# Transformer block with dilated attention, gated convolution and gated feed-forward

A Trainium2 kernel in Tile, and a series of changes to it. Each change is traced through the code, then its result is given.

The kernel normalises the input rows, transposes them into eight column chunks and keeps each as a high part and a remainder in F32R, so that a product is three TensorE matmuls. Seven-product block multiplication handles most of the first GLU and gate weights and the up projection; `weave` interleaves its steps under a manual schedule. Attention runs over three dilation groups of four heads, with partial outputs and softmax statistics spilled to DRAM, while VectorE works through the 31 convolution taps. Weights come in on the sync queue, many of them through three "wr" slots and seven "wh" and "wl" slots, and the large activations rotate through 32 "d" slots of 4,096 bytes per partition. Tile derives the semaphore waits from each tile's accesses and gives a slot on only when the last access to its holder is done.

## The inputs

The reference program's inputs, by name, type and shape:

~~~text
x: float32 [1, 1024, 1024]
w_in: float32 [1, 1024, 8704]
b_gate: float32 [1, 2048]
rel_bias: float32 [32, 12]
w_attn_out: float32 [1, 512, 1024]
conv_dw_w: float32 [1, 31, 1024]
conv_dw_b: float32 [1, 1024]
conv_ln_g: float32 [1, 1024]
conv_ln_b: float32 [1, 1024]
conv_pw_w: float32 [1, 1024, 1024]
w_out: float32 [1, 1024, 1024]
norm_mix_pre: float32 [1, 1024]
norm_mix_post: float32 [1, 1024]
norm_ffn_pre: float32 [1, 1024]
norm_ffn_post: float32 [1, 1024]
w_up: float32 [1, 1024, 5632]
ffn_conv_w: float32 [1, 3, 5632]
ffn_conv_b: float32 [1, 5632]
w_down: float32 [1, 2816, 1024]
~~~

## The kernel

This version passes the check below. Parts that the changes do not touch are left out, as marked.

~~~python
import math
from contextlib import ExitStack
import numpy as np
import concourse.bass as bass
import concourse.tile as tile
from concourse import mybir
from concourse.masks import make_identity
from concourse._compat import with_exitstack
F32 = mybir.dt.float32
F32R = mybir.dt.float32r
I32 = mybir.dt.int32
AF = mybir.ActivationFunctionType
ALU = mybir.AluOpType
AX = mybir.AxisListType
P = 128
S = 1024
D = 1024
KC = D // P
NT = S // P
NH = 4
HD = 128
DFF = 2816
NF = DFF // P
TAPS = 31
RMS_EPS = 1e-6
LN_EPS = 1e-5
MASK = 1e30
LAG = 2000
QSCALE = HD ** -0.5
DILATION = (1, 4, 16)
BW = (384, 384, 256)
BOFF = (0, 384, 768)
BCOLS = 1024
def t5_bucket(dist):
    dist = np.asarray(dist)
    d = np.maximum(dist, 1).astype(np.float32)
    large = 16 + (np.log(d / np.float32(16)) / np.float32(math.log(2048 / 16)) * np.float32(16)).astype(np.int32)
    return np.where(dist < 16, dist, np.minimum(large, 31))
# ... lines 39 to 54 left out
def score_tiles(g):
    out = []
    for n in range(NT):
        first = n == 0 if g == 0 else n % 2 == 0 if g == 1 else True
        if first:
            out.append((n * P, P, P if g < 2 else 0))
        else:
            out.append(((n - 1) * P, 2 * P, 0))
    return out
@with_exitstack
def trunk_kernel(ctx: ExitStack, tc: tile.TileContext, a, out):
    nc = tc.nc
    PSUM = bass.MemoryType.PSUM
    const = ctx.enter_context(tc.tile_pool(name="const", bufs=1))
    wpool = ctx.enter_context(tc.tile_pool(name="wpool", bufs=1))
    dpool = ctx.enter_context(tc.tile_pool(name="dpool", bufs=32))
    psum = ctx.enter_context(tc.tile_pool(name="psum", bufs=1, space=PSUM))
    dram = ctx.enter_context(tc.tile_pool(name="dram", bufs=1, space=bass.MemoryType.DRAM))
    def pp_tile():
        return psum.tile([P, S], F32, tag="pp", name="pp", bufs=2)
    banks = [0]
    def ps_tile(shape=(P, 512), tag=None):
        if tag is None:
            tag = ("ps", "pt", "ps", "po")[banks[0] % 4]
            banks[0] += 1
        return psum.tile(list(shape), F32, tag=tag, name=tag, bufs=2 if tag == "ps" else 1)
    n_tiles = [0]
    def dt(dtype=F32, shape=(P, S)):
        n_tiles[0] += 1
        return dpool.tile(list(shape), dtype, tag="d", name=f"d{n_tiles[0]}", uniquify=True)
    def f(ap):
        return ap.bitcast(F32)
    ident = const.tile([P, P], F32, name="ident")
    make_identity(nc, ident)
    mix_g = const.tile([P, KC], F32, name="mix_g")
    ffn_g = const.tile([P, KC], F32, name="ffn_g")
    conv_w = const.tile([P, KC, TAPS], F32, name="conv_w")
    conv_b = const.tile([P, KC], F32, name="conv_b")
    gate_b = const.tile([P, 2 * KC], F32, name="gate_b")
    ffn_w = const.tile([P, 2 * NF, 3], F32, name="ffn_w")
    ffn_b = const.tile([P, 2 * NF], F32, name="ffn_b")
    def small_loads():
        nc.gpsimd.dma_start(ffn_g, a["ffn_g"])
        nc.gpsimd.dma_start(conv_w, a["conv_w"])
        nc.gpsimd.dma_start(conv_b, a["conv_b"])
        nc.gpsimd.dma_start(gate_b, a["gate_b"])
        nc.gpsimd.dma_start(ffn_w, a["ffn_w"])
        nc.gpsimd.dma_start(ffn_b, a["ffn_b"])
    def rsqrt_of(ss, scale, eps, pool, tag, n=1):
        h = pool.tile([P, n], F32, tag=f"{tag}h", name=f"{tag}h", bufs=2)
        y = pool.tile([P, n], F32, tag=f"{tag}y", name=f"{tag}y", bufs=2)
        t = pool.tile([P, n], F32, tag=f"{tag}t", name=f"{tag}t", bufs=2)
# ... lines 107 to 119 left out
    def transposed(rows, parts, gain, tag=None):
        n = len(rows)
        for k in range(KC):
            pt = ps_tile((P, n, P), tag)
            for t in range(n):
                nc.tensor.transpose(pt[:, t, :], rows[t][:, k * P:(k + 1) * P], ident)
            pt = pt.rearrange("p a b -> p (a b)")
            hi, lo = parts(k)
            nc.scalar.activation(hi, pt, AF.Copy, scale=gain[:, k:k + 1])
            nc.vector.scalar_tensor_tensor(lo, pt, gain[:, k:k + 1], f(hi), op0=ALU.mult, op1=ALU.subtract)
    def split(raw, shape, pool, tag, bufs):
        hi = pool.tile(list(shape), F32R, tag=f"{tag}h", name=f"{tag}h", bufs=bufs)
        lo = pool.tile(list(shape), F32R, tag=f"{tag}l", name=f"{tag}l", bufs=bufs)
        nc.scalar.copy(hi, raw)
        nc.vector.tensor_sub(lo, raw, f(hi))
        return hi, lo
    def load_pair(src, groups):
        res = []
        for g in range(groups):
            raw = wpool.tile([P, 2, 256], F32, tag="wr", name="wr", bufs=3)
            nc.sync.dma_start(raw, src[g])
            res.append(split(raw, (P, 2, 256), wpool, "w", 7))
        return res
    def load_v(g, k):
        raw = wpool.tile([P, NH * HD], F32, tag="wr", name="wr", bufs=3)
        nc.sync.dma_start(raw, a["w_v"][g, k])
        return split(raw, (P, NH * HD), wpool, "w", 7)
    def mm3(ps, lh, ll, rh, rl, first, last):
        nc.tensor.matmul(ps, lh, rh, start=first, stop=False)
        nc.tensor.matmul(ps, lh, rl, start=False, stop=False)
        nc.tensor.matmul(ps, ll, rh, start=False, stop=last)
    def project(w, c, x, ps, halves=(0, 1)):
        nk = 2 * len(w)
        cs = slice(c * P, c * P + P)
        for h in halves:
            for k in range(nk):
                wh, wl = w[k // 2]
                xh, xl = x(k, h)
                mm3(ps[:, h * 512:h * 512 + 512], wh[:, k % 2, cs], wl[:, k % 2, cs], xh, xl, k == 0, k == nk - 1)
    def wsplit(raw):
        return split(raw, (P, 512), wpool, "w", 7)
    WEIGHT = {"P1": "a11", "P2": "a12", "P3": "s4", "P4": "a22", "P5": "s1", "P6": "s2", "P7": "s3"}
    OPERAND = {"P1": "B11", "P2": "B21", "P3": "B22", "P4": "T4", "P5": "T1", "P6": "T2", "P7": "T3"}
    AT = {"P1": 2, "P5": 4, "P2": 7, "P6": 8, "P7": 10, "P3": 12, "P4": 13}
    RAWS = ("a11", "a12", "a21", "a22")
    AHEAD = 5
    LO, HI = slice(0, 512), slice(512, 1024)
    def product(ps, w, X, x, first, last, open_=False):
        for k in range(4):
            cs = slice(k * P, k * P + P)
            xh, xl = X[x, k]
            for n, (wp, xp) in enumerate(((w[0], xh), (w[0], xl), (w[1], xh))):
                nc.tensor.matmul(ps, wp[:, cs], xp, start=first and k == 0 and n == 0,
                                 stop=last and k == 3 and n == 2, skip_group_check=open_)
    class Seven:
        raws = {}
        def __init__(self, src, X, j):
            self.src, self.X, self.j = src, X, j
            self.t = {}
        def load(self, name, q):
            self.t[name] = self.raws[name]()
            nc.sync.dma_start(self.t[name], self.src[q])
        def sum_(self, name, op, a, b):
            self.t[name] = self.sum_tile()
            getattr(nc.gpsimd, op)(self.t[name], self.t[a], self.t[b])
        def split(self, p):
            self.t[p] = wsplit(self.t[WEIGHT[p]])
        def multiply(self, p):
            if p == "P1":
                self.b1, self.b2 = [ps_tile(tag=tag) for tag in (("ps", "ps"), ("pt", "po"))[self.n % 2]]
            b = self.b1 if p in ("P1", "P2", "P3") else self.b2
            product(b, self.t[p], self.X, OPERAND[p], p in ("P1", "P5"), False, True)
        def take(self, p):
            if p == "P5":
                self.gate = self.out_tile()
                nc.scalar.copy(self.gate[:, HI], self.b2)
                nc.scalar.copy(self.b2, self.b1)
            elif p == "P2":
                nc.scalar.copy(self.gate[:, LO], self.b1)
            elif p == "P6":
                nc.scalar.copy(self.b1, self.b2)
            elif p == "P7":
                self.val = self.out_tile()
# ... lines 203 to 205 left out
            elif p == "P4":
                nc.scalar.copy(self.val[:, LO], self.b2)
        def steps(self):
            yield from ((AT[p], 0, lambda p=p: self.multiply(p)) for p in AT)
            yield from ((AT[p] - AHEAD, 2, lambda p=p: self.split(p)) for p in AT)
            yield from ((AT[p], 5, lambda p=p: self.take(p)) for p in AT)
            for at, name, q in ((-5, "a21", 2), (-5, "a22", 3), (-5, "a11", 0), (0, "a12", 1), (5, "a22", 3)):
                yield at, 1, lambda name=name, q=q: self.load(name, q)
            for at, *args in ((-3, "s1", "tensor_add", "a21", "a22"), (-2, "s3", "tensor_sub", "a11", "a21"),
                              (-1, "s2", "tensor_sub", "s1", "a11"), (3, "s4", "tensor_sub", "a12", "s2")):
                yield at, 3, lambda args=args: self.sum_(*args)
            for at, what in self.after():
                yield at, 4, what
    def weave(pairs, sum_tile, extra=()):
        todo = list((at, rank, -1, what) for at, rank, what in extra)
        for n, pair in enumerate(pairs):
            pair.n, pair.sum_tile = n, sum_tile
            todo += [(7 * n + at, rank, n, what) for at, rank, what in pair.steps()]
        with tc.manual_schedule():
            for *_, what in sorted(todo, key=lambda x: x[:3]):
                what()
    with ExitStack() as mix:
        hTh, hTl = [], []
        def full(xh, xl):
            return lambda k, h: (xh[k][:, h * 512:h * 512 + 512], xl[k][:, h * 512:h * 512 + 512])
        h_in = full(hTh, hTl)
        convn = dram.tile([S, D], F32, name="convn")
        oscr = dram.tile([S, 3, NH, HD], F32, name="oscr")
        mscr = dram.tile([S, 3, NH, 2], F32, name="mscr")
        sigc = dram.tile([KC, P, S], F32, name="sigc")
        vscr = dram.tile([12, BCOLS], F32, name="vscr")
        bscr = dram.tile([12, P, BW[0]], F32, name="bscr")
        cinscr = dram.tile([KC, P, S], F32, name="cinscr")
        def conv_taps(m, cin, acc):
            yield lambda: nc.vector.tensor_scalar(acc, cin[:, 0:S], conv_w[:, m, 0:1], conv_b[:, m:m + 1],
                                                  op0=ALU.mult, op1=ALU.add)
            for k in range(1, TAPS):
                yield lambda k=k: nc.vector.scalar_tensor_tensor(acc, cin[:, k:k + S], conv_w[:, m, k:k + 1], acc,
                                                                 op0=ALU.mult, op1=ALU.add)
        def conv_half(nat, acc, q, tag=None):
            pt = ps_tile((P, 4, P), "pt") if tag is None else pp_tile()[:, 0:512].rearrange("p (a b) -> p a b", b=P)
            for k in range(4):
                nc.tensor.transpose(pt[:, k, :], acc[:, (4 * q + k) * P:(4 * q + k + 1) * P], ident)
            nc.scalar.copy(nat[:, q * 512:(q + 1) * 512], pt.rearrange("p a b -> p (a b)"))
        def conv_store(m, nat):
            nc.gpsimd.dma_start(
                convn.rearrange("(n p) (m c) -> p n m c", p=P, c=P)[:, :, m, :],
                nat[:, 0:S].rearrange("p (n c) -> p n c", c=P))
        with tc.tile_pool(name="pre", bufs=1) as pre:
            def raw_tile():
                return pre.tile([P, 512], F32, tag="wq", name="wq", bufs=2)
            def early_tile():
                return wpool.tile([P, 512], F32, tag="wr", name="wr", bufs=3)
            def u_tile():
                return pre.tile([P, S], F32, tag="u", name="u", bufs=4)
            def cin_tile():
                return pre.tile([P, TAPS - 1 + S], F32, tag="cin", name="cin", bufs=2)
            xt = [dt() for _ in range(NT)]
            for i in range(4):
                nc.sync.dma_start(xt[i], a["x"][i * P:(i + 1) * P, :])
            nc.scalar.dma_start(mix_g, a["mix_g"])
            early = [early_tile()]
            nc.gpsimd.tensor_copy(early[0][0:1, 0:1], xt[3][0:1, 0:1])
            for i in range(4, 8):
                nc.gpsimd.dma_start(xt[i], a["x"][i * P:(i + 1) * P, :])
            small_loads()
            hTh += [dt(F32R) for _ in range(KC)]
            hTl += [dt(F32R) for _ in range(KC)]
            def norm_rows(T0, n):
                rows = xt[T0:T0 + n]
                ss = pre.tile([P, 4], F32, tag="ss", name="ss", bufs=2)
                for t in range(n):
                    sq = dt()
                    nc.scalar.activation(sq, rows[t], AF.Square, accum_out=ss[:, t:t + 1])
                r = rsqrt_of(ss[:, :n], 1.0 / D, RMS_EPS, pre, f"rx{n}", n)
                for t in range(n):
                    if n == 4 and t >= 2:
                        nc.scalar.mul(rows[t], rows[t], r[:, t:t + 1])
                    else:
                        nc.vector.tensor_scalar(rows[t], rows[t], r[:, t:t + 1], None, op0=ALU.mult)
                return rows
            for T0, n in ((0, 2), (2, 2)):
                ts = slice(T0 * P, (T0 + n) * P)
                transposed(norm_rows(T0, n), lambda k: (hTh[k][:, ts], hTl[k][:, ts]), mix_g)
            X = {}
            for k in range(KC):
                for b, h in (("B11", LO), ("B12", HI)) if k < 4 else (("B21", LO), ("B22", HI)):
                    X[b, k % 4] = (hTh[k][:, h], hTl[k][:, h])
            cins = [cin_tile() for _ in range(2)]
            kept = {}
            def glu_plain(h):
                for j in range(2):
                    if j == 0:
                        both = pp_tile()
                        pss = [both[:, LO], both[:, HI]]
                    else:
                        pss = [ps_tile(tag=tag) for tag in (("ps", "ps"), ("pt", "po"))[h]]
                    for c, ps in enumerate(pss):
                        for kh in range(2):
                            key = j, 2 * c + kh
                            if h == 0 or key not in kept:
                                raw = early.pop() if early else early_tile()
                                nc.sync.dma_start(raw, a["w_glu"][key])
                                w = wsplit(raw)
                                if len(kept) < 6:
                                    kept[key] = w
                            else:
                                w = kept[key]
                            product(ps, w, X, ("B11", "B21", "B12", "B22")[2 * h + kh], kh == 0, kh == 1)
                    cs = slice(TAPS - 1 + h * 512, TAPS - 1 + (h + 1) * 512)
                    nc.scalar.activation(cins[j][:, cs], pss[0], AF.Sigmoid)
                    nc.vector.tensor_mul(cins[j][:, cs], pss[1], cins[j][:, cs])
            for cin in cins:
                nc.gpsimd.memset(cin[:, 0:TAPS - 1], 0.0)
            glu_plain(0)
            rows = norm_rows(4, 4)
            def parts(x, hi, lo):
                nc.scalar.copy(hi, x)
                nc.vector.tensor_sub(lo, x, f(hi))
            wide = [u_tile() for _ in range(4)]
            for k in range(4):
                for n, tag in enumerate(("pt", "po")):
# ... lines 328 to 334 left out
            def operand(name, k, x):
                t = dt(F32R, (P, 2, 512))
                parts(x, t[:, 0], t[:, 1])
                X[name, k] = (t[:, 0], t[:, 1])
# ... lines 339 to 357 left out
            class Mix(Seven):
                raws = {"a11": raw_tile, "a12": raw_tile, "a21": early_tile, "a22": early_tile}
                out_tile = staticmethod(u_tile)
            class Glu(Mix):
                def after(self):
                    g = lambda: self.gate
                    return ((13, lambda: nc.scalar.activation(g(), g(), AF.Sigmoid)),
                            (14, lambda: nc.vector.tensor_mul(g(), g(), self.val)),
                            (15, lambda: nc.gpsimd.dma_start(cinscr[self.j], g())))
            class Gates(Mix):
                def open_(self, x, m):
                    nc.scalar.activation(x, x, AF.Sigmoid, bias=gate_b[:, KC + m:KC + m + 1])
                def after(self):
                    m = 2 * self.j
                    return ((13, lambda: self.open_(self.gate, m)),
                            (14, lambda: nc.gpsimd.dma_start(sigc[m], self.gate)),
                            (14, lambda: self.open_(self.val, m + 1)),
                            (15, lambda: nc.gpsimd.dma_start(sigc[m + 1], self.val)))
            extra = []
            acc = [None]
            def conv_start():
                acc[0] = pre.tile([P, S], F32, tag="acc", name="acc", bufs=1)
# ... lines 380 to 387 left out
            weave([Glu(a["w_glu"][m], X, m) for m in range(2, KC)] + [Gates(a["w_gc"][m], X, m) for m in range(4)],
                  lambda: pre.tile([P, 512], F32, tag="ws", name="ws", bufs=4), extra)
        with tc.tile_pool(name="att", bufs=1) as att:
            relb = att.tile([33, 12], F32, name="relb")
            sel = att.tile([33, BCOLS], F32, tag="cin", name="sel", bufs=2)
            vrow = att.tile([12, BCOLS], F32, tag="cin", name="vrow", bufs=2)
# ... lines 394 to 401 left out
            for g in range(3):
                nc.gpsimd.dma_start(
                    bscr[4 * g:4 * g + 4, :, :BW[g]],
                    vscr[4 * g:4 * g + 4, BOFF[g]:BOFF[g] + BW[g]].unsqueeze(1).to_broadcast((4, P, BW[g])))
            ready = []
            def conv(m):
                cin = att.tile([P, TAPS - 1 + S], F32, tag="cin", name="cin", bufs=2)
                acc = att.tile([P, S], F32, tag="acc", name="acc", bufs=2)
                nc.gpsimd.memset(cin[:, 0:TAPS - 1], 0.0)
                nc.gpsimd.dma_start(cin[:, TAPS - 1:], cinscr[m])
                with tc.high_priority(offset=-LAG):
                    for tap in conv_taps(m, cin, acc):
                        tap()
                ready.append((m, cin, acc))
            def conv_out():
                m, nat, acc = ready.pop(0)
                for q in range(2):
                    conv_half(nat, acc, q)
                conv_store(m, nat)
            def perm(ap, g):
                if g == 0:
                    return ap
                r = 4 if g == 1 else 8
                return ap.rearrange("p (i r) -> p r i", r=r)
            def blocks(ap, g):
                if g == 0:
                    return ap
                r = 4 if g == 1 else 8
                return ap.rearrange("p (r i) -> p r i", r=r)
            def values_of(g):
                vt = [dt(F32R, (P, NH, 2, HD)) for _ in range(NT)]
                st = 1 if g == 0 else 4 if g == 1 else 8
                for half in range(2):
                    pv = [pp_tile() for _ in range(2)]
                    for k in range(KC):
                        wh, wl = load_v(g, k)
                        for t4 in range(4):
                            T = half * 4 + t4
                            o = T * P if g == 0 else (T % 2) * 512 + T // 2 if g == 1 else T
                            ps = pv[t4 // 2][:, (t4 % 2) * 512:(t4 % 2) * 512 + 512]
                            sl = slice(o, o + (P - 1) * st + 1, st)
                            nc.tensor.matmul(ps, hTh[k][:, sl], wh, start=k == 0, stop=False)
                            nc.tensor.matmul(ps, hTh[k][:, sl], wl, start=False, stop=False)
                            nc.tensor.matmul(ps, hTl[k][:, sl], wh, start=False, stop=k == KC - 1)
                    for t4 in range(4):
                        src = pv[t4 // 2][:, (t4 % 2) * 512:(t4 % 2) * 512 + 512].rearrange("p (j c) -> p j c", c=HD)
                        dst = vt[half * 4 + t4]
                        tag = ("sn", "pe")[t4 % 2]
                        raw = att.tile([P, 2, 256], F32, tag=tag, name=tag, bufs=2)
                        raw = raw.rearrange("p a (b c) -> p (a b) c", c=HD)
                        nc.scalar.copy(raw, src)
                        nc.scalar.copy(dst[:, :, 0, :], raw)
                        nc.vector.tensor_sub(dst[:, :, 1, :], raw, f(dst[:, :, 0, :]))
                return vt
            def head(g, j, vt, n_out):
                bt = att.tile([P, 256], F32, tag="bias", name="bias", bufs=2)
                bw = 256 if g < 2 else 128
                nc.gpsimd.dma_start(
                    bt[:, 0:bw],
                    bass.AP(tensor=bscr.tensor, offset=bscr[4 * g + j, 0, P - 1].offset,
                            ap=[[BW[0] - 1, P], [1, bw]]))
                w = load_pair(a["w_qk"][g * NH + j], 4)
                pq, pk = pp_tile(), pp_tile()
                qh, ql, kh, kl = (dt(F32R) for _ in range(4))
                project(w, 0, h_in, pq)
                nc.scalar.activation(blocks(qh, g), perm(pq, g), AF.Copy, scale=-QSCALE)
                nc.vector.scalar_tensor_tensor(blocks(ql, g), perm(pq, g), -QSCALE, blocks(f(qh), g),
                                               op0=ALU.mult, op1=ALU.subtract)
                project(w, 1, h_in, pk)
                nc.scalar.copy(blocks(kh, g), perm(pk, g))
                nc.vector.tensor_sub(blocks(kl, g), perm(pk, g), blocks(f(kh), g))
                for _ in range(n_out):
                    conv_out()
                core(g, j, bt, (qh, ql, kh, kl), vt)
            def core(g, j, bt, qk, vt):
                tiles = score_tiles(g)
                steps = list(range(0, NT, 2))
                ost = att.tile([P, NT, HD], F32, tag="ost", name="ost", bufs=2)
                ml = att.tile([P, NT, 2], F32, tag="ml", name="ml", bufs=2)
                def scores(T2):
                    qh, ql, kh, kl = qk
                    ps = ps_tile((P, 2, 256), "ps")
                    for t in range(2):
                        k0, nk, b0 = tiles[T2 + t]
                        qs = slice((T2 + t) * P, (T2 + t + 1) * P)
                        ks = slice(k0, k0 + nk)
                        mm3(ps[:, t, :nk], qh[:, qs], ql[:, qs], kh[:, ks], kl[:, ks], True, True)
                    return ps
                def softmax(T2, ps):
                    sn = att.tile([P, 2, 256], F32, tag="sn", name="sn", bufs=2)
                    pe = att.tile([P, 2, 256], F32, tag="pe", name="pe", bufs=2)
                    for t in range(2):
                        k0, nk, b0 = tiles[T2 + t]
                        nc.vector.tensor_tensor_reduce(
                            out=sn[:, t, :nk], in0=ps[:, t, :nk], in1=bt[:, b0:b0 + nk], scale=1.0,
                            scalar=3e38, op0=ALU.add, op1=ALU.min, accum_out=ml[:, T2 + t, 0:1])
                        nc.scalar.activation(pe[:, t, :nk], sn[:, t, :nk], AF.Exp, bias=ml[:, T2 + t, 0:1],
                                             scale=-1.0, accum_out=ml[:, T2 + t, 1:2])
                    return pe
                def values(T2, pe):
                    idx = [(t, b) for t in range(2) for b in range(tiles[T2 + t][1] // P)]
                    n = len(idx)
                    pt = ps_tile((P, 4, P), "pt")
                    for i, (t, b) in enumerate(idx):
                        nc.tensor.transpose(pt[:, i, :], pe[:, t, b * P:(b + 1) * P], ident)
                    th = att.tile([P, 4, P], F32R, tag="th", name="th", bufs=2)
                    tl = att.tile([P, 4, P], F32R, tag="tl", name="tl", bufs=2)
                    nc.scalar.copy(th[:, :n, :], pt[:, :n, :])
                    nc.vector.tensor_sub(tl[:, :n, :], pt[:, :n, :], f(th[:, :n, :]))
                    po = ps_tile((P, 2, 2 * HD), "po")
                    for i, (t, b) in enumerate(idx):
                        kb = tiles[T2 + t][0] // P + b
                        vk = vt[kb][:, j]
                        last = b == tiles[T2 + t][1] // P - 1
                        nc.tensor.matmul(po[:, t, :], th[:, i, :], vk.rearrange("p a c -> p (a c)"),
                                         start=b == 0, stop=False)
                        nc.tensor.matmul(po[:, t, 0:HD], tl[:, i, :], vk[:, 0, :], start=False, stop=last)
                    o = ost[:, T2:T2 + 2, :]
                    nc.scalar.copy(o, po[:, :, 0:HD])
                    nc.vector.tensor_add(o, po[:, :, HD:], o)
                    if T2 == NT - 2:
                        spill()
                def spill():
                    for scr, src in ((oscr, ost), (mscr, ml)):
                        if g == 0:
                            dst = scr.rearrange("(n q) g j e -> q n g j e", q=P)[:, :, g, j, :]
                            nc.gpsimd.dma_start(dst, src)
                        elif g == 1:
                            dst = scr.rearrange("(n q r) g j e -> q r n g j e", n=2, r=4)
                            for r in range(4):
                                nc.gpsimd.dma_start(dst[:, r, :, g, j, :], src[:, 2 * r:2 * r + 2, :])
                        else:
                            dst = scr.rearrange("(q b) g j e -> q b g j e", b=8)[:, :, g, j, :]
                            nc.gpsimd.dma_start(dst, src)
                ps = [scores(st) for st in steps[:2]]
                pe = softmax(steps[0], ps[0])
                for i, st in enumerate(steps):
                    if i + 2 < len(steps):
                        ps.append(scores(steps[i + 2]))
                    nxt = softmax(steps[i + 1], ps[i + 1]) if i + 1 < len(steps) else None
                    values(st, pe)
                    pe = nxt
            convs = {(0, 1): [2], (0, 3): [3], (1, 1): [4], (1, 3): [5], (2, 0): [6], (2, 2): [7]}
            for g in range(3):
                vt = values_of(g)
                for j in range(NH):
                    head(g, j, vt, len(ready) if (g, j) in ((0, 3), (1, 1), (1, 3), (2, 0), (2, 2)) else 0)
                    for m in convs.get((g, j), ()):
                        conv(m)
            ga = {}
            def gates(mp):
                w = load_pair(a["w_gate"][mp], 4)
                for c in range(2):
                    m = 2 * mp + c
                    pg = pp_tile()
                    project(w, c, h_in, pg)
                    ga[m] = dt()
                    nc.scalar.activation(ga[m], pg, AF.Sigmoid, bias=gate_b[:, m:m + 1])
            while ready:
                conv_out()
            mls = att.tile([P, NT, 3, NH, 2], F32, tag="bias", name="mls", bufs=2)
            beta = const.tile([P, NT, 3, NH], F32, name="beta")
            wsum = att.tile([P, NT, NH], F32, name="wsum")
            def weights():
                nc.gpsimd.dma_start(mls, mscr.rearrange("(n q) g j e -> q n g j e", q=P))
                nm, l = mls[:, :, :, :, 0], mls[:, :, :, :, 1]
                nc.vector.tensor_tensor(wsum, nm[:, :, 0], nm[:, :, 1], op=ALU.min)
                nc.vector.tensor_tensor(wsum, wsum, nm[:, :, 2], op=ALU.min)
                for g in range(3):
                    nc.vector.tensor_sub(beta[:, :, g], wsum, nm[:, :, g])
                nc.scalar.activation(beta, beta, AF.Exp)
                for g in range(3):
                    nc.vector.tensor_mul(l[:, :, g], l[:, :, g], beta[:, :, g])
                nc.vector.tensor_add(wsum, l[:, :, 0], l[:, :, 1])
                nc.vector.tensor_add(wsum, wsum, l[:, :, 2])
                nc.vector.reciprocal(wsum, wsum)
                for g in range(3):
                    nc.vector.tensor_mul(beta[:, :, g], beta[:, :, g], wsum)
            weights()
            for mp in range(2):
                gates(mp)
        with tc.tile_pool(name="mid", bufs=1) as mid:
            ln_g = mid.tile([P, KC], F32, name="ln_g")
            ln_b = mid.tile([P, KC], F32, name="ln_b")
            nc.scalar.dma_start(ln_g, a["ln_g"])
            nc.scalar.dma_start(ln_b, a["ln_b"])
            def nat_tile():
                return mid.tile([P, S], F32, tag="nat", name="nat", bufs=5)
            aTh, aTl = [], []
            def merge(n):
                if not aTh:
                    aTh.extend(dt(F32R) for _ in range(NH))
                    aTl.extend(dt(F32R) for _ in range(NH))
                ld = mid.tile([P, 3, NH, HD], F32, tag="ld", name="ld", bufs=2)
                nc.sync.dma_start(ld, oscr[n * P:(n + 1) * P])
                for g in range(3):
                    nc.vector.tensor_mul(ld[:, g], ld[:, g], beta[:, n, g].unsqueeze(2).to_broadcast((P, NH, HD)))
                nc.vector.tensor_add(ld[:, 0], ld[:, 0], ld[:, 1])
                nc.vector.tensor_add(ld[:, 0], ld[:, 0], ld[:, 2])
                pt = ps_tile((P, 4, P))
                for j in range(NH):
                    nc.tensor.transpose(pt[:, j, :], ld[:, 0, j, :], ident)
                cs = slice(n * P, (n + 1) * P)
                for j in range(NH):
                    nc.scalar.copy(aTh[j][:, cs], pt[:, j, :])
                    nc.vector.tensor_sub(aTl[j][:, cs], pt[:, j, :], f(aTh[j][:, cs]))
            for n in range(NT):
                if n % 4 == 0:
                    gates(2 + n // 4)
                merge(n)
            cT = {}
            def norm_half(h):
                nat = []
                for t in range(4 * h, 4 * h + 4):
                    x = nat_tile()
                    nc.sync.dma_start(x, convn[t * P:(t + 1) * P, :])
                    st = mid.tile([P, 2, 6], F32, tag="st", name="st", bufs=2)
                    mv = mid.tile([P, 2], F32, tag="mv", name="mv", bufs=2)
                    for q in range(2):
                        nc.vector.bn_stats(st[:, q, :], x[:, q * 512:(q + 1) * 512])
                    nc.vector.bn_aggr(mv, st)
                    r = rsqrt_of(mv[:, 1:2], 1.0, LN_EPS, mid, "ln")
                    nc.vector.tensor_scalar(x, x, mv[:, 0:1], r, op0=ALU.subtract, op1=ALU.mult)
                    nat.append(x)
                for k in range(KC):
                    pt = ps_tile((P, 4, P))
                    for t in range(4):
                        nc.tensor.transpose(pt[:, t, :], nat[t][:, k * P:(k + 1) * P], ident)
                    s = mid.tile([P, 512], F32, tag="s", name="s", bufs=2)
                    nc.scalar.activation(s, pt.rearrange("p a b -> p (a b)"), AF.Silu,
                                         scale=ln_g[:, k:k + 1], bias=ln_b[:, k:k + 1])
                    cT[k, h] = dt(F32R, (P, 2, 512))
                    nc.scalar.copy(cT[k, h][:, 0], s)
                    nc.vector.tensor_sub(cT[k, h][:, 1], s, f(cT[k, h][:, 0]))
            def y_a(mp):
                w = load_pair(a["w_attn_out"][mp], 2)
                for c in range(2):
                    py = pp_tile()
                    project(w, c, full(aTh, aTl), py)
                    nc.vector.tensor_mul(ga[2 * mp + c], py, ga[2 * mp + c])
            y_a(0)
            norm_half(0)
# ... lines 644 to 647 left out
            mT = {}
            for mp in range(4):
                w = load_pair(a["conv_pw"][mp], 4)
                for c in range(2):
                    m = 2 * mp + c
                    gc = nat_tile()
                    nc.sync.dma_start(gc, sigc[m])
                    py = pp_tile()
                    project(w, c, lambda k, h: (cT[k, h][:, 0], cT[k, h][:, 1]), py)
                    for h in range(2):
# ... lines 658 to 660 left out
                        nc.vector.tensor_add(gc[:, ts], gc[:, ts], ga[m][:, ts])
                        nc.scalar.copy(mT[m, h][:, 0], gc[:, ts])
                        nc.vector.tensor_sub(mT[m, h][:, 1], gc[:, ts], f(mT[m, h][:, 0]))
        x2s = dram.tile([S, D], F32, name="x2s")
        h2T, X = {}, {}
        tok = ctx.enter_context(tc.tile_pool(name="tok", bufs=1))
        def u_tile():
            return tok.tile([P, S], F32, tag="u", name="u", bufs=6)
        with tc.tile_pool(name="res", bufs=1) as res:
            post = res.tile([P, D], F32, name="post")
            nc.scalar.dma_start(post, a["norm_mix_post"].to_broadcast((P, D)))
            wo = {}
            for q in range(2):
                for k in range(KC):
                    raw = wpool.tile([P, 512], F32, tag="wr", name="wr", bufs=3)
                    nc.sync.dma_start(raw, a["w_out"][k * P:(k + 1) * P, q * 512:(q + 1) * 512])
                    if q == 0 and k < 7:
                        wo[k, q] = split(raw, (P, 512), wpool, "w", 7)
                    else:
                        t = dt(F32R, (P, 2, 512))
                        nc.scalar.copy(t[:, 0], raw)
                        nc.vector.tensor_sub(t[:, 1], raw, f(t[:, 0]))
                        wo[k, q] = (t[:, 0], t[:, 1])
            def nat2(tag, bufs):
                return res.tile([P, D], F32, tag=tag, name=tag, bufs=bufs)
            for h in range(2):
                h2 = []
                for t in range(4):
                    T = 4 * h + t
                    xr = nat2("xr", 2)
                    nc.sync.dma_start(xr, a["x"][T * P:(T + 1) * P, :])
                    po = pp_tile()
                    ts = slice(t * P, (t + 1) * P)
# ... lines 694 to 698 left out
                    ss = res.tile([P, 4], F32, tag="ss", name="ss", bufs=2)
# ... lines 700 to 722 left out
        def parts(x):
            t = dt(F32R, (P, 2, 512))
            nc.scalar.copy(t[:, 0], x)
            nc.vector.tensor_sub(t[:, 1], x, f(t[:, 0]))
            return t[:, 0], t[:, 1]
# ... lines 728 to 758 left out
    with tc.tile_pool(name="ffn", bufs=1) as ffn:
        fscr = dram.tile([NF, P, S], F32, name="fscr")
        uscr = dram.tile([2, 2, P, S], F32, name="uscr")
        def scaled(src, c):
            o = u_tile()
            nc.scalar.activation(o, src, AF.Identity, scale=ffn_w[:, c, 2:3], bias=ffn_b[:, c:c + 1])
            return o
        def taps(o, src, c):
            for k in (1, 0):
                d = 2 - k
                nc.vector.scalar_tensor_tensor(o[:, d:], src[:, :S - d], ffn_w[:, c, k:k + 1], o[:, d:],
                                               op0=ALU.mult, op1=ALU.add)
        def raw_tile(early=False):
            if early:
                return wpool.tile([P, 512], F32, tag="wr", name="wr", bufs=3)
            return ffn.tile([P, 512], F32, tag="wq", name="wq", bufs=5)
        def quadrant(j, q):
            raw = raw_tile(True)
            nc.sync.dma_start(raw, a["w_up"][j, q])
            return raw
# ... lines 779 to 803 left out
        def plain_out(j):
            o = []
            for c in range(2):
                u = u_tile()
                nc.gpsimd.dma_start(u, uscr[j, c])
                o.append(scaled(u, c * NF + j))
                taps(o[c], u, c * NF + j)
            nc.scalar.activation(o[0], o[0], AF.Gelu_apprx_tanh)
            nc.vector.tensor_mul(o[0], o[0], o[1])
            nc.gpsimd.dma_start(fscr[j], o[0])
        class Up(Seven):
            raws = {name: (lambda: ffn.tile([P, 512], F32, tag="wq", name="wq", bufs=5)) for name in RAWS}
            out_tile = staticmethod(u_tile)
            def __init__(self, j):
                super().__init__(a["w_up"][j], X, j)
            def scale_gate(self):
                self.og = scaled(self.gate, self.j)
            def scale_val(self):
                self.ov = scaled(self.val, NF + self.j)
            def taps_gate(self):
                taps(self.og, self.gate, self.j)
            def gelu(self):
                nc.scalar.activation(self.og, self.og, AF.Gelu_apprx_tanh)
            def taps_val(self):
                taps(self.ov, self.val, NF + self.j)
            def join(self):
                nc.vector.tensor_mul(self.og, self.og, self.ov)
            def store(self):
                nc.gpsimd.dma_start(fscr[self.j], self.og)
            def after(self):
                return ((13, self.scale_gate), (14, self.taps_gate), (14, self.scale_val), (15, self.gelu),
                        (15, self.taps_val), (16, self.join), (17, self.store))
        up_plain((0, 1))
        weave([Up(n + 2) for n in range(NF - 2)], lambda: ffn.tile([P, 512], F32, tag="ws", name="ws", bufs=4))
# ... lines 838 to 840 left out
        def finish(T, banks):
# ... lines 842 to 846 left out
            ss = ffn.tile([P, 2], F32, tag="ss", name="ss", bufs=2)
            for q, cs in enumerate(cols):
                sq = ffn.tile([P, 512], F32, tag="ws", name="sq", bufs=4)
# ... lines 850 to 871 left out
            def step(t, k, ft, w):
                ts = slice(t * P, (t + 1) * P)
                for q in range(2):
                    mm3(banks[t][q], ft[:, 0, ts], ft[:, 1, ts], *w[q], k == 2, k == 1)
# ... lines 876 to 889 left out
def _pairs(w, cols):
    K, N = w.shape
    blk = w.reshape(K // 256, 2, P, N // P, P)
    out = []
    for c0, c1 in cols:
        out.append(np.stack([blk[:, :, :, c0], blk[:, :, :, c1]], axis=3).transpose(0, 2, 1, 3, 4))
    return np.ascontiguousarray(np.stack(out).reshape(len(cols), K // 256, P, 2, 256))
def _quads(w, cols):
    blk = w.reshape(2, 4, P, w.shape[1] // P, P)
    out = [blk[:, :, :, c].transpose(0, 2, 1, 3).reshape(2, P, 512) for pair in cols for c in pair]
    return np.ascontiguousarray(np.stack(out).reshape(len(cols), 4, P, 512))
_OUT = ((1, S, D), "float32")
# ... lines 902 to 904 left out
    def vec(v):
        return np.ascontiguousarray(v.reshape(-1, P).T)
# ... lines 907 to 928 left out
def kernel(**inputs):
# ... lines 930 to 933 left out
    for name, v in _layout({k: np.asarray(v) for k, v in inputs.items()}).items():
        v = np.ascontiguousarray(v)
        arrays[f"in_{name}_dram"] = v
        a[name] = nc.dram_tensor(f"in_{name}_dram", v.shape, mybir.dt.from_np(v.dtype), kind="ExternalInput").ap()
    out = nc.dram_tensor("out_0_dram", _OUT[0], mybir.dt.from_np(np.dtype(_OUT[1])), kind="ExternalOutput").ap()
# ... lines 939 to 943 left out
~~~

## The check

Each version is built for the chip and then run in the instruction-level simulator with its race detector on. The run must end, and the outputs must be finite and agree with the reference within bounds. A version can fail by a data race (a PSUM bank conflict among them), a semaphore race, a deadlock, NaN or inf, wrong values, a read of memory that it has not written, or a refusal by the build. The simulator fills memory that was never written with NaN and refuses most reads of bytes that still belong to an earlier tile. Tile gives a tile its slot at its first write; tiles of one tag take their slots in the order in which the code first writes them, while other ready work may be reordered; a deadlock over slots is found when the kernel is built.

## Change 1, to the kernel above

~~~diff
--- before.py
+++ after.py
@@ -284,7 +284,7 @@
                     else:
                         nc.vector.tensor_scalar(rows[t], rows[t], r[:, t:t + 1], None, op0=ALU.mult)
                 return rows
-            for T0, n in ((0, 2), (2, 2)):
+            for T0, n in ((0, 1), (1, 3)):
                 ts = slice(T0 * P, (T0 + n) * P)
                 transposed(norm_rows(T0, n), lambda k: (hTh[k][:, ts], hTl[k][:, ts]), mix_g)
             X = {}
@@ -446,7 +446,7 @@
                     for t4 in range(4):
                         src = pv[t4 // 2][:, (t4 % 2) * 512:(t4 % 2) * 512 + 512].rearrange("p (j c) -> p j c", c=HD)
                         dst = vt[half * 4 + t4]
-                        tag = ("sn", "pe")[t4 % 2]
+                        tag = ("sn", "pe", "th", "tl")[t4]
                         raw = att.tile([P, 2, 256], F32, tag=tag, name=tag, bufs=2)
                         raw = raw.rearrange("p a (b c) -> p (a b) c", c=HD)
                         nc.scalar.copy(raw, src)
@@ -592,7 +592,7 @@
                 if not aTh:
                     aTh.extend(dt(F32R) for _ in range(NH))
                     aTl.extend(dt(F32R) for _ in range(NH))
-                ld = mid.tile([P, 3, NH, HD], F32, tag="ld", name="ld", bufs=2)
+                ld = mid.tile([P, 3, NH, HD], F32, tag="ld", name="ld", bufs=3)
                 nc.sync.dma_start(ld, oscr[n * P:(n + 1) * P])
                 for g in range(3):
                     nc.vector.tensor_mul(ld[:, g], ld[:, g], beta[:, n, g].unsqueeze(2).to_broadcast((P, NH, HD)))
~~~

The change normalises the first four row tiles in groups of one and three, spreads the `raw` tiles of `values_of` over the tags "sn", "pe", "th" and "tl", and gives `ld` three buffers. Two things are to be checked: whether `raw` and the tiles of `values` can share the "th" and "tl" slots in turn, and whether a third `ld` buffer fits in SBUF beside the other open pools.

`raw` is `[P, 2, 256]` in F32, 2,048 bytes per partition, and so are `th` and `tl` as `[P, 4, P]`; each tag has `bufs=2`. One `values_of` call writes two `raw` tiles under "th" and two under "tl". `nc.scalar.copy(raw, src)` writes each, and the copy and `tensor_sub` into `dst` read it. In the first group `dst` takes a "d" slot freed by tiles from before attention, and later one freed by earlier heads, whose `th` and `tl` tiles stand ahead of `raw` in the order and end with those heads' matmuls. No holder needs the tile that waits for it, so the slots pass on in turn.

`ld` takes 3 × 4 × 128 × 4 = 6,144 bytes, so three take 18,432. With five `nat` tiles (20,480), two `s` (4,096) and 200 bytes of small tiles, the printed tiles of `mid` take 43,208. The printed tiles of `att`, now closed, take 43,552 beside the same `const`, `wpool` and `dpool`, so the third buffer fits.

The norm groups write columns 0–127 and 128–511, all that `LO` reads.

Verdict: it passes the check.

Result: the version passed the check.

## Change 2, on top of change 1

~~~diff
--- before.py
+++ after.py
@@ -264,10 +264,6 @@
             for i in range(4):
                 nc.sync.dma_start(xt[i], a["x"][i * P:(i + 1) * P, :])
             nc.scalar.dma_start(mix_g, a["mix_g"])
-            early = [early_tile()]
-            nc.gpsimd.tensor_copy(early[0][0:1, 0:1], xt[3][0:1, 0:1])
-            for i in range(4, 8):
-                nc.gpsimd.dma_start(xt[i], a["x"][i * P:(i + 1) * P, :])
             small_loads()
             hTh += [dt(F32R) for _ in range(KC)]
             hTl += [dt(F32R) for _ in range(KC)]
@@ -304,7 +300,7 @@
                         for kh in range(2):
                             key = j, 2 * c + kh
                             if h == 0 or key not in kept:
-                                raw = early.pop() if early else early_tile()
+                                raw = early_tile()
                                 nc.sync.dma_start(raw, a["w_glu"][key])
                                 w = wsplit(raw)
                                 if len(kept) < 6:
@@ -318,6 +314,8 @@
             for cin in cins:
                 nc.gpsimd.memset(cin[:, 0:TAPS - 1], 0.0)
             glu_plain(0)
+            for i in range(4, 8):
+                nc.sync.dma_start(xt[i], a["x"][i * P:(i + 1) * P, :])
             rows = norm_rows(4, 4)
             def parts(x, hi, lo):
                 nc.scalar.copy(hi, x)
@@ -446,12 +444,8 @@
                     for t4 in range(4):
                         src = pv[t4 // 2][:, (t4 % 2) * 512:(t4 % 2) * 512 + 512].rearrange("p (j c) -> p j c", c=HD)
                         dst = vt[half * 4 + t4]
-                        tag = ("sn", "pe", "th", "tl")[t4]
-                        raw = att.tile([P, 2, 256], F32, tag=tag, name=tag, bufs=2)
-                        raw = raw.rearrange("p a (b c) -> p (a b) c", c=HD)
-                        nc.scalar.copy(raw, src)
-                        nc.scalar.copy(dst[:, :, 0, :], raw)
-                        nc.vector.tensor_sub(dst[:, :, 1, :], raw, f(dst[:, :, 0, :]))
+                        nc.scalar.copy(dst[:, :, 0, :], src)
+                        nc.vector.tensor_sub(dst[:, :, 1, :], src, f(dst[:, :, 0, :]))
                 return vt
             def head(g, j, vt, n_out):
                 bt = att.tile([P, 256], F32, tag="bias", name="bias", bufs=2)
@@ -541,11 +535,11 @@
                     nxt = softmax(steps[i + 1], ps[i + 1]) if i + 1 < len(steps) else None
                     values(st, pe)
                     pe = nxt
-            convs = {(0, 1): [2], (0, 3): [3], (1, 1): [4], (1, 3): [5], (2, 0): [6], (2, 2): [7]}
+            convs = {(0, 0): [2], (0, 2): [3], (1, 0): [4], (1, 2): [5], (2, 0): [6], (2, 2): [7]}
             for g in range(3):
                 vt = values_of(g)
                 for j in range(NH):
-                    head(g, j, vt, len(ready) if (g, j) in ((0, 3), (1, 1), (1, 3), (2, 0), (2, 2)) else 0)
+                    head(g, j, vt, j % 2 if (g, j) != (2, 3) else 0)
                     for m in convs.get((g, j), ()):
                         conv(m)
             ga = {}
@@ -557,11 +551,20 @@
                     project(w, c, h_in, pg)
                     ga[m] = dt()
                     nc.scalar.activation(ga[m], pg, AF.Sigmoid, bias=gate_b[:, m:m + 1])
+            for mp in range(2):
+                gates(mp)
             while ready:
                 conv_out()
-            mls = att.tile([P, NT, 3, NH, 2], F32, tag="bias", name="mls", bufs=2)
-            beta = const.tile([P, NT, 3, NH], F32, name="beta")
-            wsum = att.tile([P, NT, NH], F32, name="wsum")
+        with tc.tile_pool(name="mid", bufs=1) as mid:
+            ln_g = mid.tile([P, KC], F32, name="ln_g")
+            ln_b = mid.tile([P, KC], F32, name="ln_b")
+            nc.scalar.dma_start(ln_g, a["ln_g"])
+            nc.scalar.dma_start(ln_b, a["ln_b"])
+            def nat_tile():
+                return mid.tile([P, S], F32, tag="nat", name="nat", bufs=5)
+            mls = mid.tile([P, NT, 3, NH, 2], F32, name="mls")
+            beta = mid.tile([P, NT, 3, NH], F32, name="beta")
+            wsum = mid.tile([P, NT, NH], F32, name="wsum")
             def weights():
                 nc.gpsimd.dma_start(mls, mscr.rearrange("(n q) g j e -> q n g j e", q=P))
                 nm, l = mls[:, :, :, :, 0], mls[:, :, :, :, 1]
@@ -577,22 +580,12 @@
                 nc.vector.reciprocal(wsum, wsum)
                 for g in range(3):
                     nc.vector.tensor_mul(beta[:, :, g], beta[:, :, g], wsum)
-            weights()
-            for mp in range(2):
-                gates(mp)
-        with tc.tile_pool(name="mid", bufs=1) as mid:
-            ln_g = mid.tile([P, KC], F32, name="ln_g")
-            ln_b = mid.tile([P, KC], F32, name="ln_b")
-            nc.scalar.dma_start(ln_g, a["ln_g"])
-            nc.scalar.dma_start(ln_b, a["ln_b"])
-            def nat_tile():
-                return mid.tile([P, S], F32, tag="nat", name="nat", bufs=5)
             aTh, aTl = [], []
             def merge(n):
                 if not aTh:
                     aTh.extend(dt(F32R) for _ in range(NH))
                     aTl.extend(dt(F32R) for _ in range(NH))
-                ld = mid.tile([P, 3, NH, HD], F32, tag="ld", name="ld", bufs=3)
+                ld = mid.tile([P, 3, NH, HD], F32, tag="ld", name="ld", bufs=2)
                 nc.sync.dma_start(ld, oscr[n * P:(n + 1) * P])
                 for g in range(3):
                     nc.vector.tensor_mul(ld[:, g], ld[:, g], beta[:, n, g].unsqueeze(2).to_broadcast((P, NH, HD)))
@@ -605,6 +598,7 @@
                 for j in range(NH):
                     nc.scalar.copy(aTh[j][:, cs], pt[:, j, :])
                     nc.vector.tensor_sub(aTl[j][:, cs], pt[:, j, :], f(aTh[j][:, cs]))
+            weights()
             for n in range(NT):
                 if n % 4 == 0:
                     gates(2 + n // 4)
~~~

The change loads `xt[4]` to `xt[7]` after `glu_plain(0)`, splits values straight from PSUM, reschedules `conv` and `conv_out`, and moves `weights()` and its tiles into `mid`. Two things are to be checked: whether `xt[4]` to `xt[7]` obtain "d" slots and their data before `norm_rows(4, 4)` reads them, and whether `ready` holds an entry at every `conv_out()` call that `head` makes.

Tag "d" has 32 slots. Its first writes run: `xt[0]` to `xt[3]` (4), one `sq`, the sixteen `hTh` and `hTl` tiles, three `sq`, then `xt[4]` to `xt[7]`, which makes 28. `glu_plain(0)` lies between and writes "wr", "wh", "wl", PSUM and `cins`, none of them "d". The four `sq` of `norm_rows(4, 4)` bring the count to exactly 32, so no tile up to there waits for a slot. Each `nc.sync.dma_start(xt[i], ...)` precedes the `AF.Square` read of the same tile, and Tile makes that read wait for the DMA's semaphore. `glu_plain(0)` itself reads "B11" and "B21", columns 0–511, which row tiles 0–3 fill.

`conv` appends after heads (0, 0), (0, 2), (1, 0), (1, 2), (2, 0) and (2, 2). `j % 2` asks for one `conv_out()` in heads (0, 1), (0, 3), (1, 1), (1, 3) and (2, 1), each right after one of those appends. Head (2, 3) asks for none, and `while ready:` takes the last. Every `ready.pop(0)` finds one entry.

Verdict: it passes the check.

Result: the version passed the check.

## Change 3, on top of change 2

~~~diff
--- before.py
+++ after.py
@@ -314,8 +314,6 @@
             for cin in cins:
                 nc.gpsimd.memset(cin[:, 0:TAPS - 1], 0.0)
             glu_plain(0)
-            for i in range(4, 8):
-                nc.sync.dma_start(xt[i], a["x"][i * P:(i + 1) * P, :])
             rows = norm_rows(4, 4)
             def parts(x, hi, lo):
                 nc.scalar.copy(hi, x)
~~~

The change deletes the loop after `glu_plain(0)` that copies rows of `a["x"]` into `xt[4]` to `xt[7]`. Two things are to be checked: whether the first writes under tag "d" still follow an order in which every tile gets a slot, and whether each of `xt[4]` to `xt[7]` is written before `norm_rows(4, 4)` reads it.

Tag "d" has 32 slots. Its first writes are `xt[0]` to `xt[3]`, one `sq`, sixteen `hTh` and `hTl` tiles and three more `sq`, 24 in all when the groups `(0, 1)` and `(1, 3)` are done. `glu_plain(0)` writes "wr", "wh", "wl", PSUM and `cins` only. The next `sq` is the 25th tile, so every tile written up to there gets a slot without a wait.

`xt = [dt() for _ in range(NT)]` names eight tiles and fills none. The load loop that remains is `for i in range(4):`, for rows 0 to 511; the deleted loop carried rows 512 to 1023. After `glu_plain(0)`, `norm_rows(4, 4)` takes `xt[4:8]`. Its first instruction is `nc.scalar.activation(sq, rows[t], AF.Square, ...)` with `rows[0]` equal to `xt[4]`. The scaling that writes `xt[4]` in place comes later and reads it too. With no write ahead of it, the Square read has nothing to wait for and meets bytes never filled with `x`. A chip would normalise stray bytes here, so the harm is real there as well.

Verdict: it reads memory that it has not written, or goes out of bounds.

Result: the version read memory that it had not written, or went out of bounds.

~~~text
RuntimeError: Attempt to read data for sbuf tensor d5_95 (id: 18) accessed memory that's uninitialized
~~~

## Change 4, on top of change 1

~~~diff
--- before.py
+++ after.py
@@ -264,10 +264,6 @@
             for i in range(4):
                 nc.sync.dma_start(xt[i], a["x"][i * P:(i + 1) * P, :])
             nc.scalar.dma_start(mix_g, a["mix_g"])
-            early = [early_tile()]
-            nc.gpsimd.tensor_copy(early[0][0:1, 0:1], xt[3][0:1, 0:1])
-            for i in range(4, 8):
-                nc.gpsimd.dma_start(xt[i], a["x"][i * P:(i + 1) * P, :])
             small_loads()
             hTh += [dt(F32R) for _ in range(KC)]
             hTl += [dt(F32R) for _ in range(KC)]
@@ -284,7 +280,7 @@
                     else:
                         nc.vector.tensor_scalar(rows[t], rows[t], r[:, t:t + 1], None, op0=ALU.mult)
                 return rows
-            for T0, n in ((0, 1), (1, 3)):
+            for T0, n in ((0, 2), (2, 2)):
                 ts = slice(T0 * P, (T0 + n) * P)
                 transposed(norm_rows(T0, n), lambda k: (hTh[k][:, ts], hTl[k][:, ts]), mix_g)
             X = {}
@@ -304,7 +300,7 @@
                         for kh in range(2):
                             key = j, 2 * c + kh
                             if h == 0 or key not in kept:
-                                raw = early.pop() if early else early_tile()
+                                raw = early_tile()
                                 nc.sync.dma_start(raw, a["w_glu"][key])
                                 w = wsplit(raw)
                                 if len(kept) < 6:
~~~

The change removes the `early` list with its one-element copy and the `nc.gpsimd` loads beside it, takes each `raw` in `glu_plain` from `early_tile()`, and groups the first norms two and two. Two things are to be checked: whether `xt[4]` to `xt[7]` are written before `norm_rows(4, 4)` reads them, and whether every `raw` is filled by its own DMA before `wsplit` reads it.

The deleted lines held `nc.gpsimd.dma_start(xt[i], ...)` over `range(4, 8)`, which carried rows 512 to 1023 in the version it starts from. The load loop left is `for i in range(4):`, so it fills `xt[0]` to `xt[3]`. The groups `(0, 2)` and `(2, 2)` and `glu_plain(0)` work from those four tiles. Then `norm_rows(4, 4)` sets `rows` to `xt[4:8]` and begins with `nc.scalar.activation(sq, rows[t], AF.Square, ...)`, whose input is all 1,024 columns of `xt[4]`. The in-place scaling, which would be that tile's first write, stands after this read and depends on its sums through `rsqrt_of`. The read therefore meets memory that never received data; a chip would square whatever bytes lay there.

Each `raw` in `glu_plain` is a `[P, 512]` tile that `nc.sync.dma_start(raw, a["w_glu"][key])` names whole. `wsplit(raw)` follows and waits for that DMA. The eight raws of `glu_plain(0)` turn over in three "wr" slots as their splits end, so this place holds; `xt[4]` breaks the version.

Verdict: it reads memory that it has not written, or goes out of bounds.

Result: the version read memory that it had not written, or went out of bounds.

~~~text
RuntimeError: Attempt to read data for sbuf tensor d5_95 (id: 18) accessed memory that's uninitialized
~~~

## Change 5, on top of change 1

~~~diff
--- before.py
+++ after.py
@@ -284,7 +284,7 @@
                     else:
                         nc.vector.tensor_scalar(rows[t], rows[t], r[:, t:t + 1], None, op0=ALU.mult)
                 return rows
-            for T0, n in ((0, 1), (1, 3)):
+            for T0, n in ((0, 2), (2, 2)):
                 ts = slice(T0 * P, (T0 + n) * P)
                 transposed(norm_rows(T0, n), lambda k: (hTh[k][:, ts], hTl[k][:, ts]), mix_g)
             X = {}
@@ -304,7 +304,7 @@
                         for kh in range(2):
                             key = j, 2 * c + kh
                             if h == 0 or key not in kept:
-                                raw = early.pop() if early else early_tile()
+                                raw = early_tile()
                                 nc.sync.dma_start(raw, a["w_glu"][key])
                                 w = wsplit(raw)
                                 if len(kept) < 6:
~~~

The change makes `glu_plain` take every `raw` from `early_tile()` while the `early` list and the copy into `early[0]` stay, and groups the first norms two and two. Two things are to be checked: whether the "wr" slot that `early[0]` takes is released for later `raw` tiles, and whether each new `raw` is wholly written by its DMA before `wsplit` reads it.

"wr" has three slots. `early[0]` takes the first at `nc.gpsimd.tensor_copy(early[0][0:1, 0:1], xt[3][0:1, 0:1])`. With `early.pop()` gone, that copy is the tile's single access, and its one input is `xt[3]`, filled by an earlier DMA. Release depends on a tile's accessors and not on the list that still names it, so the slot is free when the copy ends. The eight raws of `glu_plain(0)` follow: two fit beside `early[0]`, and the third takes a slot that the copy or a finished split has given up. Neither holder needs a later "wr" tile, so no wait closes a circle.

Each `raw` is a `[P, 512]` tile of its own, and `nc.sync.dma_start(raw, a["w_glu"][key])` writes the whole of it. `wsplit` then reads it through `nc.scalar.copy(hi, raw)` and `tensor_sub`, both waiting on that DMA. The one-element write never enters a tile that is split.

`xt[4]` to `xt[7]` keep their `nc.gpsimd` loads, and the groups `(0, 2)` and `(2, 2)` write columns 0–255 and 256–511.

Verdict: it passes the check.

Result: the version passed the check.

## Change 6, on top of change 1

~~~diff
--- before.py
+++ after.py
@@ -284,7 +284,7 @@
                     else:
                         nc.vector.tensor_scalar(rows[t], rows[t], r[:, t:t + 1], None, op0=ALU.mult)
                 return rows
-            for T0, n in ((0, 1), (1, 3)):
+            for T0, n in ((0, 2), (2, 2)):
                 ts = slice(T0 * P, (T0 + n) * P)
                 transposed(norm_rows(T0, n), lambda k: (hTh[k][:, ts], hTl[k][:, ts]), mix_g)
             X = {}
@@ -318,6 +318,8 @@
             for cin in cins:
                 nc.gpsimd.memset(cin[:, 0:TAPS - 1], 0.0)
             glu_plain(0)
+            for i in range(4, 8):
+                nc.sync.dma_start(xt[i], a["x"][i * P:(i + 1) * P, :])
             rows = norm_rows(4, 4)
             def parts(x, hi, lo):
                 nc.scalar.copy(hi, x)
~~~

The change groups the first norms two and two and adds, after `glu_plain(0)`, `nc.sync` loads of `xt[4]` to `xt[7]` beside the earlier `nc.gpsimd` ones. Two things are to be checked: whether the two norm groups fill columns 0 to 511 of `hTh` and `hTl`, and whether both loads of each tile are ordered against each other and before the accesses of `norm_rows(4, 4)`.

With `(0, 2)` and `(2, 2)`, `ts` is `slice(0, 256)` and then `slice(256, 512)`. `transposed` loops over all eight `k` in each group and puts two 128-column transposes into `pt`, 1,024 bytes of a 2,048-byte bank. The activation writes `hTh[k][:, ts]` and `scalar_tensor_tensor` writes `hTl[k][:, ts]`. The groups meet at column 256, so columns 0 to 511 are complete for "B11" and "B21".

`xt[4]` to `xt[7]` are each written twice: by `nc.gpsimd.dma_start` and, after `glu_plain(0)`, by `nc.sync.dma_start` from the same rows of `a["x"]`. The Trainium skill's DMA page says that queues do not order two DMAs and that the completion semaphore does. Both writes name one tile, so Tile makes the second wait for the first. The `AF.Square` read and the in-place scaling follow both writes in the code and wait for the second. The gpsimd load at most queues behind the copy that reads `xt[3]`, loaded earlier on sync, so no circle arises. The second write takes no new slot: 8 + 4 + 16 tiles and the last four `sq` make 32.

Verdict: it passes the check.

Result: the version passed the check.
